# A change to a kernel

A Trainium2 kernel in raw Bass. Each change is traced through the code before it is run; then its result is given, and at the end why.

## The inputs

From the reference program:

~~~python
D_MODEL = 2048
BATCH = 1
SEQ = 128
DEPTH = 1
DEC_BATCH = 1
DEC_SEQ = 512
PAST_LEN = 256
GRID_W = 64
Q_BLOCK = 128
ROPE_THETA = 10000.0
EPS = 1e-6
H_A = 8
DK_A = 64
DV_A = 2 * DK_A
H_B = 8
KV_B = 2
DH_B = 128
G_B = H_B // KV_B
A_Q = H_A * 2 * DK_A
A_K = H_A * 2 * DK_A
A_V = H_A * DV_A
A_G = H_A * DV_A
B_Q = H_B * DH_B
B_K = KV_B * DH_B
B_V = KV_B * DH_B
B_G = H_B * DH_B
D_IN = A_Q + A_K + A_V + A_G + B_Q + B_K + B_V + B_G
D_MIX = A_V + B_Q
SPLIT_POINTS = [int(s) for s in np.cumsum([A_Q, A_K, A_V, A_G, B_Q, B_K, B_V])]
kernel_name = "hymba_diff_gqa_diffusion_step"
_drawn_inputs = setup_inputs
def setup_inputs(seed: int = 0) -> dict:
    key = jax.random.key(seed)
    ks = jax.random.split(key, 24)
    f = jnp.float32
    nrm = lambda k, s: jax.random.normal(k, s, f)
    d = D_MODEL
    return {
        "x_prompt": nrm(ks[0], (BATCH, SEQ, d)),
        "x_sample": nrm(ks[1], (DEC_BATCH, DEC_SEQ, d)),
        "cache_diff_k": nrm(ks[2], (DEC_BATCH, DEPTH, PAST_LEN, H_A, 2 * DK_A)),
        "cache_diff_v": nrm(ks[3], (DEC_BATCH, DEPTH, PAST_LEN, H_A, DV_A)),
        "cache_gqa_k": nrm(ks[4], (DEC_BATCH, DEPTH, PAST_LEN, KV_B, DH_B)),
        "cache_gqa_v": nrm(ks[5], (DEC_BATCH, DEPTH, PAST_LEN, KV_B, DH_B)),
        "c": nrm(ks[6], (DEC_BATCH, d)),
        "c_ctx": nrm(ks[7], (d,)),
        "w_ada": nrm(ks[8], (DEPTH, d, 3 * d)) * (0.5 * d ** -0.5),
        "b_ada": nrm(ks[9], (DEPTH, 3 * d)) * 0.02,
        "g_norm": 1.0 + 0.05 * nrm(ks[10], (DEPTH, d)),
        "w_in": nrm(ks[11], (DEPTH, d, D_IN)) * d ** -0.5,
        "lam_q1": nrm(ks[12], (DEPTH, H_A, DK_A)) * 0.1,
        "lam_k1": nrm(ks[13], (DEPTH, H_A, DK_A)) * 0.1,
        "lam_q2": nrm(ks[14], (DEPTH, H_A, DK_A)) * 0.1,
        "lam_k2": nrm(ks[15], (DEPTH, H_A, DK_A)) * 0.1,
        "subln_g": 1.0 + 0.05 * nrm(ks[16], (DEPTH, DV_A)),
        "q_norm_g": 1.0 + 0.05 * nrm(ks[17], (DEPTH, DH_B)),
        "k_norm_g": 1.0 + 0.05 * nrm(ks[18], (DEPTH, DH_B)),
        "w_out": nrm(ks[19], (DEPTH, D_MIX, d)) * D_MIX ** -0.5,
        "g_final": 1.0 + 0.05 * nrm(ks[20], (d,)),
    }
def setup_inputs(seed=0):
    import zlib
    import numpy as np
    out = dict(_drawn_inputs(seed))
    spreads = {}
    factors = {'cache_diff_k': 2.778,
     'cache_gqa_k': 8.0,
     'cache_gqa_v': 8.0,
     'lam_q1': 6.767,
     'lam_k1': 6.133,
     'lam_q2': 8.0,
     'lam_k2': 8.0,
     'subln_g': 8.0,
     'q_norm_g': 8.0}
    for name, (base, spread) in spreads.items():
        noise = np.random.default_rng([zlib.crc32(name.encode()), seed]).standard_normal(out[name].shape)
        drawn = base * np.exp(spread * noise) if base else spread * noise
        out[name] = __import__('jax').numpy.asarray(drawn.astype(out[name].dtype))
    for name, factor in factors.items():
        out[name] = (out[name] * factor).astype(out[name].dtype)
    return out
~~~

## The kernel

This version passes the check below. Parts that the changes do not touch are left out, as marked.

~~~python
import math
from contextlib import ExitStack
import numpy as np
import concourse.bass as bass
from concourse import mybir
F32 = mybir.dt.float32
F32R = mybir.dt.float32r
ALU = mybir.AluOpType
ACT = mybir.ActivationFunctionType
AX_X = mybir.AxisListType.X
P = 128
D_MODEL = 2048
KT = D_MODEL // P
TILES = 5
LAT = 4
PAST = 2
NKEY = (LAT + PAST) * P
H_A, DK_A = 8, 64
H_B, KV_B, DH = 8, 2, 128
NCOL = 512
LAM_INIT = 0.8 - 0.6 * math.exp(0.0)
EPS = 1e-6
GRID_W = 64
A_COLS = 4 * H_A * DH
# ... lines 25 to 27 left out
KV_IT = 0
G_IT = 1
D_IT = G_IT + H_B // 2
OUT_IT = D_IT + H_A
OUTS = D_MODEL // NCOL
ITS = OUT_IT + OUTS
RING = 3
W_RING = 4
W_AHEAD = 3
RAW_RING = 2
ADA_RING = 5
GATE_SLOT = KT - 3
GATE_END = 2 * KT - 1
GATE_RING = 8
BLOCKS = KT // 2
MIX = list(range(H_A, H_A + H_B)) + list(range(H_A))
ROW_LAG = 3
N_SPILL = KT - 2
STEPS = {
# ... lines 47 to 50 left out
LAST_STEPS = dict(STEPS)
# ... lines 52 to 55 left out
LAST_STEPS[14] = [("O", 0)]
LAST_STEPS[15] = []
LAST_PLACES = {11: [1, 3, 4], 12: [2, 3, 4], 13: [3], 14: [3, 4]}
def group_kind(a):
    return "KV" if a == KV_IT else "G" if a < D_IT else "D"
def heads(a):
    return 2 if group_kind(a) == "G" else 1
def steps_at(it, s):
    out = []
    if it > OUT_IT:
        return out
    for kind, t in (LAST_STEPS if it == OUT_IT else STEPS).get(s, []):
        a = it - 1
        if kind == "O":
            a, t = a + t, 0
        if not 0 <= a < OUT_IT or (group_kind(a) == "KV" and kind != "QK"):
            continue
        out.append((kind, a, t))
    return out
def banks_of(kind, a, t):
    g = group_kind(a)
    if kind == "QK":
        return 4 if g == "KV" else 3
    if kind == "S":
        return 4 if t else 2
    if kind == "T":
        return (2 if t else 1) * (2 if g == "G" and t else 1)
    if kind == "O":
        return 2 * heads(a)
    return 1
def parts_of(kind, a, t):
    return heads(a) if kind == "V" else banks_of(kind, a, t)
def v_first(steps):
    return [kind for kind, *_ in steps][:2] == ["V", "T"]
def pieces_at(it, s):
    flat = [(*step, part) for step in steps_at(it, s) for part in range(parts_of(*step))]
    out = [[] for _ in range(TILES)]
    if it == OUT_IT and s in LAST_PLACES:
        for piece, place in zip(flat, LAST_PLACES[s]):
            out[place].append(piece)
        return out
    for i, piece in enumerate(flat):
        if len(flat) > TILES:
            out[i * TILES // len(flat)].append(piece)
        elif piece[0] == "V":
            out[TILES - 1 if s < KT - 1 else 1 + i].append(piece)
        else:
            out[i].append(piece)
    return out
def gate_pieces(s):
    def begin(s):
        return min(max(0, 2 * KT * (s - GATE_SLOT) // (GATE_END - GATE_SLOT)), 2 * KT)
    return range(begin(s), begin(s + 1))
def count_turns():
    first, place, used = {}, [], [0] * RING
    def take(key, banks):
        first[key] = len(place)
        for b in banks:
            place.append((b, used[b]))
            used[b] += 1
    take("VEC", [2])
    def block(c):
        take(("ADA", c), [c % 2])
        take(("COLS", c), [c % 2])
# ... lines 120 to 138 left out
TURN, PLACE = count_turns()
def build(nc, x_prompt, x_sample, cache_diff_k, cache_diff_v, cache_gqa_k, cache_gqa_v, c, c_ctx, w_ada,
# ... lines 141 to 155 left out
    o_spill = nc.dram_tensor("o_spill", (H_A + H_B, P, TILES * P), F32).ap()
    gate_rows = nc.dram_tensor("gate_rows", (2, D_MODEL), F32).ap()
    at = [(nc.sbuf_base + 31) // 32 * 32]
    def region(nbytes):
        start = at[0]
        at[0] += (nbytes + 31) // 32 * 32
        assert at[0] <= nc.sbuf_usable_end, (at[0], nc.sbuf_usable_end)
        return start
    def place(name, shape, dt, start):
        size = 4 * int(np.prod(shape[1:]))
        return nc.alloc_sbuf_tensor_at(name, list(shape), dt, offset=start), start + size
    def new(name, shape, dt=F32):
        return place(name, shape, dt, region(4 * int(np.prod(shape[1:]))))[0]
# ... lines 169 to 178 left out
    q_hi, e = place("q_hi", [P, 2, TILES * P], F32R, r1)
    q_lo, e = place("q_lo", [P, 2, TILES * P], F32R, e)
    k_hi, e = place("k_hi", [P, 2, NKEY + P], F32R, e)
    k_lo, e = place("k_lo", [P, 2, NKEY + P], F32R, e)
# ... lines 183 to 197 left out
    s_sb, e = place("s_sb", [P, 2, 2, NKEY], F32, e)
# ... lines 199 to 222 left out
    stat = new("stat", [P, 2, 16])
# ... lines 224 to 227 left out
    with ExitStack() as ctx:
        z_ps = ctx.enter_context(nc.psum_tensor("z_ps", [P, TILES, NCOL], F32))
        ring = [ctx.enter_context(nc.psum_tensor(f"ring{b}", [P, 512], F32)) for b in range(RING)]
        def sem(name):
            return ctx.enter_context(nc.semaphore(name))
        x_in = [sem(f"x_in{t}") for t in range(TILES)]
        vec_in, lam_in, rope_in, norm_in = sem("vec_in"), sem("lam_in"), sem("rope_in"), sem("norm_in")
        ada_in = [sem(f"ada_in{b}") for b in range(ADA_RING)]
        raw_in = [sem(f"raw_in{b}") for b in range(RAW_RING)]
        ada_used = sem("ada_used")
        id_set = sem("id_set")
        cs_step, cs_ready, mod_ready = sem("cs_step"), sem("cs_ready"), sem("mod_ready")
        x_sq, x_rstd, x_hat = sem("x_sq"), sem("x_rstd"), sem("x_hat")
        h_mod, h_hi, h_lo = sem("h_mod"), sem("h_hi"), sem("h_lo")
        w_hi_done, w_lo_done = sem("w_hi_done"), sem("w_lo_done")
        tile_done, z_full, z_free = sem("tile_done"), sem("z_full"), sem("z_free")
        bank_full = [sem(f"bank_full{b}") for b in range(RING)]
        bank_free = [sem(f"bank_free{b}") for b in range(RING)]
        act_chain, dve_chain, pool_chain = sem("act_chain"), sem("dve_chain"), sem("pool_chain")
        kv_in = sem("kv_in")
        qk_ready = sem("qk_ready")
        qk_hi_done = sem("qk_hi_done")
        v_hi_done, v_lo_done = sem("v_hi_done"), sem("v_lo_done")
        sq_ready, zr_ready, zn_ready = sem("sq_ready"), sem("zr_ready"), sem("zn_ready")
        g_exp, g_one, g_inv, g_ready = sem("g_exp"), sem("g_one"), sem("g_inv"), sem("g_ready")
        max_ready, exp_done, p_ready = sem("max_ready"), sem("exp_done"), sem("p_ready")
        pt_hi_done = sem("pt_hi_done")
        o_part, o_sq, o_rstd, og_ready = sem("o_part"), sem("o_sq"), sem("o_rstd"), sem("og_ready")
        row_out, row_in = ([sem(f"row_{w}{b}") for b in range(2)] for w in ("out", "in"))
        o_hi_done, o_lo_done = sem("o_hi_done"), sem("o_lo_done")
        state_out = sem("state_out")
        lam_ready = sem("lam_ready")
        gate_in = [sem(f"gate_in{b}") for b in range(GATE_RING)]
        gate_used, gate_bias, gate_out = sem("gate_used"), sem("gate_bias"), sem("gate_out")
        gate_b_in, x_add_in, gf_in = sem("gate_b_in"), sem("x_add_in"), sem("gf_in")
        y_add, y_sq, y_weighted, y_rstd = sem("y_add"), sem("y_sq"), sem("y_weighted"), sem("y_rstd")
        y_left, y_right, y_out = sem("y_left"), sem("y_right"), sem("y_out")
        def wait_full(eng, n):
            b, i = PLACE[n]
            eng.wait_ge(bank_full[b], i + 1)
        def wait_free(eng, n):
            b, i = PLACE[n]
            eng.wait_ge(bank_free[b], i + 1)
        def RB(n):
            return ring[PLACE[n][0]]
        def free_sem(n):
            return bank_free[PLACE[n][0]]
        def wait_tile(eng, kg):
            it, s = divmod(kg, KT)
            if s == KT - 1:
                eng.wait_ge(z_full, TILES * (it + 1))
            else:
                eng.wait_ge(tile_done, (KT - 1) * it + s + 1)
        def linker(eng, s):
            n = [0]
            def link(ins):
                n[0] += 1
                ins.then_inc(s, 1)
                eng.wait_ge(s, n[0])
            return link
        def n_step(a, t):
            return TILES * (a - 1) + t
        def attn_groups_before(a):
            return a - 1
        N_VH = [1 if group_kind(a) == "D" else 2 if group_kind(a) == "KV" else 0 for a in range(OUT_IT)]
        def qk_parts(a):
            n = TURN[("QK", a, 0)]
            g = group_kind(a)
            S, C = LAT * P, PAST * P
# ... lines 297 to 306 left out
        QKP = [len(qk_parts(a)) for a in range(OUT_IT)]
        def t_parts(a, t):
            n = TURN[("T", a, t)]
            hs = range(heads(a))
            if t == 0:
                return [(n, c, 0, 1, P * c, c == heads(a) - 1) for c in hs]
            return [(n + 2 * c + j // 4, c, j, m, 0, True) for c in hs for j, m in ((0, 4), (4, 2))]
        PT_BEFORE = {}
# ... lines 315 to 321 left out
        V_DONE, OG_DONE, G_DONE, ROW_DONE = [], [], [], []
# ... lines 323 to 333 left out
        STATE_DONE = [32 * (1 + max(0, a - D_IT + 1)) for a in range(OUT_IT)]
        KV_LOADED = [32 * (1 + max(0, a - D_IT + 1)) for a in range(OUT_IT)]
        SPILLS = [N_SPILL - H_B // 2, H_B // 2]
        def before(table, a):
            return table[a - 1] if a else 0
        def og_index(a, t, c_):
            return before(OG_DONE, a) + heads(a) * t + c_
        block = ctx.enter_context(nc.Block())
        @block.sync
        def _(sp):
# ... lines 344 to 347 left out
            def load_ada(n):
                m = n - ADA_RING
                if m >= 0 and m % 4 == 3:
                    wait_full(sp, TURN[("ADA", m // 4)])
                elif m >= 0:
                    sp.wait_ge(ada_used, 3 * (m // 4) + m % 4 + 1)
                for u in range(2):
                    sp.dma_start(ada_raw[:, n % ADA_RING, :, u, :], ada_b[n // 4, n % 4, u]
                                 ).then_inc(ada_in[n % ADA_RING], 16)
            def load_w(j):
# ... lines 358 to 361 left out
                if D_IT <= it < OUT_IT:
                    for u in range(2):
                        sp.dma_start(dst[:, u, :].rearrange("p (s c) -> p s c", s=4),
                                     wa_v[it - D_IT, :, s + u]).then_inc(raw_in[j % RAW_RING], 16)
                    return
                if it == KV_IT:
# ... lines 368 to 378 left out
            def load_gate(m):
                if m >= GATE_RING:
                    sp.wait_ge(gate_used, m - GATE_RING + 1)
                elif m == 0:
                    wait_full(sp, TURN[("ADA", BLOCKS - 1)])
                elif m == 5:
                    for u in range(2):
                        wait_full(sp, TURN[("HT", KT - 1)] + u)
                k, u = divmod(m, 2)
                c0 = 2 * D_MODEL + u * (D_MODEL // 2)
                sp.dma_start(gate_raw[m % GATE_RING], ada_v[k, :, c0:c0 + D_MODEL // 2]
                             ).then_inc(gate_in[m % GATE_RING], 16)
# ... lines 391 to 418 left out
        def _(pe):
            def claim(n):
                b, i = PLACE[n]
                if i:
                    pe.wait_ge(bank_free[b], i)
                return ring[b]
            def filled(ins, n):
                ins.then_inc(bank_full[PLACE[n][0]], 1)
            def split_matmul(out, hi_l, lo_l, hi_r, lo_r, start=True, stop=True):
                pe.matmul(out, hi_l, hi_r, start=start, stop=False)
                pe.matmul(out, hi_l, lo_r, start=False, stop=False)
                return pe.matmul(out, lo_l, hi_r, start=False, stop=stop)
# ... lines 431 to 450 left out
            def columns(c_):
                n = TURN[("COLS", c_)]
                wait_free(pe, TURN[("ADA", c_)])
                filled(pe.transpose(claim(n)[:, 0:P], ada_rows[:, 0:P], ident[:, :]), n)
            def h_transpose(kt, u):
                n = TURN[("HT", kt)] + u
                bank = claim(n)
                for i, t in enumerate(range(1, TILES) if u == 0 else [0]):
                    if kt == 0 and u == 0:
                        pe.wait_ge(x_hat, t + 1)
                    ins = pe.transpose(bank[:, P * i:P * (i + 1)], x_sb[:, t, P * kt:P * (kt + 1)], ident[:, :])
                filled(ins, n)
# ... lines 463 to 478 left out
            def project_tile(it, s, t):
                b = (it * KT + s) % W_RING
                tok = slice(P * t, P * (t + 1))
                return split_matmul(z_ps[:, t, :], xt_hi[:, s, tok], xt_lo[:, s, tok], w_hi[:, b, :],
                                    w_lo[:, b, :], start=(s == 0), stop=(s == KT - 1))
# ... lines 484 to 502 left out
            def transpose(bank, col, src):
                return pe.transpose(bank[:, col:col + P], src, ident[:, :])
            def step_qk(a, part):
                n = TURN[("QK", a, 0)] + part
                g = group_kind(a)
                if part == 0:
                    pe.wait_ge(qk_ready, a + 1)
                    if g != "G":
                        pe.wait_ge(kv_in, KV_LOADED[a])
                bank = claim(n)
                if part < 2:
                    for t in range(1, TILES):
                        ins = transpose(bank, P * (t - 1), zs[:, t, DH * part:DH * (part + 1)])
                elif g == "G":
                    for c_ in range(2):
                        ins = transpose(bank, P * c_, zs[:, 0, DH * c_:DH * (c_ + 1)])
                else:
                    c_ = part - 2 if g == "KV" else 0
                    for j in range(PAST):
                        transpose(bank, P * j, kv_raw[:, 0, j, DH * c_:DH * (c_ + 1)])
                    if g == "KV":
                        ins = transpose(bank, P * PAST, zs[:, 0, DH * c_:DH * (c_ + 1)])
                    else:
                        transpose(bank, P * PAST, zs[:, 0, DH:2 * DH])
                        ins = transpose(bank, P * PAST + P, zs[:, 0, 0:DH])
                filled(ins, n)
            def step_s(a, t, part):
                n = TURN[("S", a, t)] + part
                if t == 0 and part == 0:
                    for u in range(3):
                        wait_free(pe, TURN[("QK", a, 0)] + u)
                if t == 0:
                    c_, k0, kn, q0 = part, NKEY, P, LAT * P
                else:
                    (c_, u), q0 = divmod(part, 2), P * (t - 1)
                    k0, kn = ((0, 512), (512, NKEY - 512))[u]
                if group_kind(a) == "D":
                    rows, qh, kh = slice(DK_A * c_, DK_A * (c_ + 1)), 0, 0
                else:
                    rows, qh, kh = slice(0, P), c_, (a - G_IT) // 2
                filled(split_matmul(claim(n)[:, 0:kn], q_hi[rows, qh, q0:q0 + P], q_lo[rows, qh, q0:q0 + P],
                                    k_hi[rows, kh, k0:k0 + kn], k_lo[rows, kh, k0:k0 + kn]), n)
            def step_t(a, t, part):
                if part == 0:
                    pe.wait_ge(p_ready, n_step(a, t) + 1)
                turn = TURN[("T", a, t)] + part
                bank = claim(turn)
                for n, c_, j0, m, col, _ in t_parts(a, t):
                    for j in range(m if n == turn else 0):
                        ins = transpose(bank, col + P * j, s_sb[:, t % 2, c_, P * (j0 + j):P * (j0 + j + 1)])
                filled(ins, turn)
            def step_v(a, t, c_):
                n = TURN[("V", a, t)]
                if c_ == 0:
                    pe.wait_ge(v_lo_done, V_DONE[a])
                    for m, *_ in t_parts(a, t):
                        wait_free(pe, m)
                bank = claim(n) if c_ == 0 else RB(n)
                tiles = [(0, 0)] if t == 0 else [(j, j + 1) for j in range(LAT + PAST)]
                vh = 0 if group_kind(a) == "D" else (a - G_IT) // 2
                o = 2 * DH * c_
                for j, vt in tiles:
                    keys = slice(P * j, P * (j + 1))
                    pe.matmul(bank[:, o:o + 2 * DH], pt_hi[:, c_, keys], v_hl[:, vh, vt, :],
                              start=(j == 0), stop=False, skip_group_check=True)
                    ins = pe.matmul(bank[:, o:o + DH], pt_lo[:, c_, keys], v_hl[:, vh, vt, 0:DH],
                                    start=False, stop=(j == tiles[-1][0]), skip_group_check=True)
                if c_ == heads(a) - 1:
                    filled(ins, n)
            def step_o(a, part):
                n = TURN[("O", a, 0)] + part
                c_ = part // 2
                d = slice(DH * c_, DH * (c_ + 1))
                if part == 0:
                    pe.wait_ge(og_ready, OG_DONE[a])
                bank = claim(n)
                for i, t in enumerate(range(1, TILES) if part % 2 == 0 else [0]):
                    ins = transpose(bank, P * i, og[:, t, d])
                filled(ins, n)
# ... lines 582 to 629 left out
        def _(act):
            link = linker(act, act_chain)
            def copy(out, in_, **kw):
                return act.activation(out, in_, ACT.Copy, **kw)
            wait_free(act, TURN["VEC"])
            act.activation(cs_t[:, :], vec[:, 0:32], ACT.Exp, scale=-1.0).then_inc(cs_step, 1)
            for t in range(TILES):
                act.wait_ge(x_in[t], 16)
                if t:
                    act.wait_ge(x_sq, t)
                act.activation(z_ps[:, 0:4, :], x_sb[:, t, :].rearrange("p (b n) -> p b n", b=4), ACT.Square,
                               accum_out=stat[:, 0, t:t + 1]).then_inc(x_sq, 1)
            def modulate(kt):
                if kt % 2 == 0:
# ... lines 644 to 648 left out
                act.activation(row_st[:, kt % 2, P:], RB(n)[:, 0:LAT * P], ACT.Identity,
                               bias=mod_b[:, kt, 0:1], scale=mod_a[:, kt, 0:1]).then_inc(free_sem(n), 1)
                n += 1
                wait_full(act, n)
                act.activation(row_st[:, kt % 2, 0:P], RB(n)[:, 0:P], ACT.Identity,
                               bias=mod_b[:, kt, 1:2], scale=mod_a[:, kt, 1:2]).then_inc(free_sem(n), 1)
            def split_w(kg):
                j = kg // 2
                act.wait_ge(raw_in[j % RAW_RING], 32 * (j // RAW_RING + 1))
                if kg >= W_RING:
                    wait_tile(act, kg - W_RING)
                copy(w_hi[:, kg % W_RING, :], w_raw[:, j % RAW_RING, kg % 2, :]).then_inc(w_hi_done, 1)
            def zs_free(it):
                if it:
                    act.wait_ge(qk_ready, it)
                    act.wait_ge(v_lo_done, V_DONE[it - 1])
                    act.wait_ge(g_ready, G_DONE[it - 1])
                    act.wait_ge(state_out, STATE_DONE[it - 1])
                    wait_free(act, TURN[("QK", it - 1, 0)] + banks_of("QK", it - 1, 0) - 1)
            def z_out(it, t):
                act.wait_ge(z_full, TILES * it + t + 1)
                copy(zs[:, t, :], z_ps[:, t, :]).then_inc(z_free, 1)
            def v_hi(a):
                g = group_kind(a)
                if g == "G":
                    return
                act.wait_ge(z_free, TILES * (a + 1))
                for c_ in range(N_VH[a]):
                    v0 = (2 * DH if g == "D" else 2 * DH + DH * c_)
                    copy(v_hl[:, c_, 0:TILES, 0:DH], zs[:, :, v0:v0 + DH]).then_inc(v_hi_done, 1)
                act.wait_ge(kv_in, KV_LOADED[a])
                for c_ in range(N_VH[a]):
                    copy(v_hl[:, c_, TILES:, 0:DH], kv_raw[:, 1, :, DH * c_:DH * (c_ + 1)]).then_inc(v_hi_done, 1)
            def gate_exp(a):
                if group_kind(a) == "KV":
                    return
                act.wait_ge(z_free, TILES * (a + 1))
                act.wait_ge(og_ready, before(OG_DONE, a))
                if a == G_IT:
                    wait_full(act, TURN["GATE"])
                w = DH * heads(a)
                act.activation(sg[:, :, 0:w], zs[:, :, NCOL - w:NCOL], ACT.Exp, scale=-1.0).then_inc(g_exp, 1)
            def qk_his(a):
                for n, col, w, hi, _, _ in qk_parts(a):
                    wait_full(act, n)
                    copy(hi, RB(n)[:, col:col + w]).then_inc(qk_hi_done, 1)
            def scores_out(a, t):
                n = TURN[("S", a, t)]
                if group_kind(a) == "G" and t == 0:
                    act.wait_ge(zr_ready, a + 1)
                parts = [(0, P)] if t == 0 else [(0, 512), (512, 256)]
                for c_ in range(2):
                    for k0, kn in parts:
                        wait_full(act, n)
                        scale = DK_A ** -0.5 if group_kind(a) == "D" else stat[:, 1, 2 * t + c_:2 * t + c_ + 1]
                        copy(s_sb[:, t % 2, c_, k0:k0 + kn], RB(n)[:, 0:kn],
                             scale=scale).then_inc(free_sem(n), 1)
                        n += 1
            def exps(a, t):
                m = n_step(a, t)
                act.wait_ge(max_ready, m + 1)
                kn = NKEY if t else P
                for c_ in range(2):
                    row = s_sb[:, t % 2, c_, 0:kn]
                    act.activation(row, row, ACT.Exp, bias=nmax[:, t, c_:c_ + 1],
                                   accum_out=den[:, t, c_:c_ + 1]).then_inc(exp_done, 1)
            def pt_his(a, t):
                for n, c_, j0, w, col, _ in t_parts(a, t):
                    wait_full(act, n)
                    copy(pt_hi[:, c_, P * j0:P * (j0 + w)], RB(n)[:, col:col + P * w]).then_inc(pt_hi_done, 1)
            def o_low(a, t):
                n = TURN[("V", a, t)]
                m = n_step(a, t)
                act.wait_ge(og_ready, og_index(a, t, 0) - heads(a) if t >= 2 else before(OG_DONE, a))
                wait_full(act, n)
                h = heads(a)
                copy(o_sum[:, t % 2, 0:DH * h].rearrange("p (c d) -> p c d", c=h),
                     RB(n)[:, 0:2 * DH * h].rearrange("p (c u d) -> p c u d", c=h, u=2)[:, :, 1, :]
                     ).then_inc(o_part, 1)
            def o_squares(a, t):
                if group_kind(a) != "D":
                    return
                m = n_step(a, t)
                wait_free(act, TURN[("V", a, t)])
                act.activation(sq_o[:, t % 2, :], o_sum[:, t % 2, 0:DH], ACT.Square, scale=rden[:, t, 0:1],
                               accum_out=ms[:, t, 0:1]).then_inc(o_sq, 1)
            def rows_out(a):
                n = TURN[("O", a, 0)]
                for c_ in range(heads(a)):
                    r = before(ROW_DONE, a) + c_
                    if r < N_SPILL:
                        if a > G_IT:
                            act.wait_ge(row_out[c_], 16 * (a - G_IT))
                        else:
                            act.wait_ge(h_lo, KT)
                        wait_full(act, n)
                        copy(row_st[:, c_, P:], RB(n)[:, 0:LAT * P]).then_inc(free_sem(n), 1)
                        wait_full(act, n + 1)
                        copy(row_st[:, c_, 0:P], RB(n + 1)[:, 0:P]).then_inc(free_sem(n + 1), 1)
                    else:
                        wait_tile(act, KT * OUT_IT - 1)
                        wait_full(act, n)
                        copy(xt_hi[:, r, P:], RB(n)[:, 0:LAT * P]).then_inc(o_hi_done, 1)
                        wait_full(act, n + 1)
                        copy(xt_hi[:, r, 0:P], RB(n + 1)[:, 0:P]).then_inc(o_hi_done, 1)
                    n += 2
            def row_hi(r):
                act.wait_ge(row_in[r % 2], 16 * (r // 2 + 1))
                wait_tile(act, KT * (OUT_IT - 1) + r)
                copy(xt_hi[:, r, :], row_st[:, r % 2, :]).then_inc(o_hi_done, 1)
            def squares(m):
                cc, t = divmod(m, TILES)
                act.wait_ge(y_add, m + 1)
                if m:
                    act.wait_ge(y_sq, m)
                act.activation(y_junk[:, :], y_sb[:, t, NCOL * cc:NCOL * (cc + 1)], ACT.Square,
                               accum_out=ssq[:, t, cc:cc + 1]).then_inc(y_sq, 1)
            def final_scale(t):
                cols = y_sb[:, t, 0:NCOL * (OUTS - 1)]
                act.wait_ge(y_rstd, t + 1)
                if t == 0:
                    act.wait_ge(y_weighted, OUTS - 1)
                copy(cols, cols, scale=stat[:, 1, t:t + 1]).then_inc(y_left, 1)
            modulate(0)
            for kg in range(W_AHEAD):
# ... lines 774 to 833 left out
        def _(dve):
# ... lines 835 to 837 left out
            wait_full(dve, n)
            dve.tensor_copy(vec[:, :], RB(n)[:, 0:96]).then_inc(free_sem(n), 1)
            wait_free(dve, n)
            dve.wait_ge(cs_step, 1)
# ... lines 842 to 844 left out
            def modulation_rows(c_):
                n = TURN[("ADA", c_)]
                wait_full(dve, n)
                for j in range(4):
                    rows = slice(32 * j, 32 * j + 2)
                    ins = dve.tensor_copy(ada_rows[rows, 0:P], RB(n)[rows, 0:P])
                ins.then_inc(free_sem(n), 1)
            def modulation_columns(c_):
                n = TURN[("COLS", c_)]
                wait_full(dve, n)
                cols = RB(n)[:, 0:P].rearrange("p (j q) -> p j q", j=4)
                kts = slice(2 * c_, 2 * c_ + 2)
                def vec_of(first):
                    return vec[:, first + 2 * c_:first + 2 * c_ + 2].unsqueeze(2).broadcast_to([P, 2, 2])
                link(dve.scalar_tensor_tensor(mod_a[:, kts, :], cols[:, 0:2, 0:2], 1.0, vec_of(48 + KT), ALU.add,
                                              ALU.add))
                dve.tensor_tensor(mod_b[:, kts, :], cols[:, 2:4, 0:2], vec_of(48), ALU.add).then_inc(free_sem(n), 1)
                dve.tensor_tensor(mod_a[:, kts, :], mod_a[:, kts, :], vec_of(32), ALU.mult).then_inc(mod_ready, 1)
            modulation_rows(0)
            modulation_columns(0)
            for t in range(TILES):
                dve.wait_ge(x_rstd, t + 1)
                dve.tensor_scalar(x_sb[:, t, :], x_sb[:, t, :], stat[:, 1, t:t + 1], None, ALU.mult).then_inc(x_hat, 1)
            def minus_lambda():
                dve.wait_ge(lam_in, 64)
                link(dve.tensor_tensor(lam_raw[:, 0:2, :], lam_raw[:, 0:2, :], lam_raw[:, 2:4, :], ALU.mult))
                dve.tensor_reduce(lam[:, 0:2, :], lam_raw[:, 0:2, :].rearrange("p u (h d) -> p u h d", h=H_A), AX_X,
                                  ALU.add).then_inc(lam_ready, 1)
                dve.wait_ge(lam_ready, 2)
                link(dve.tensor_tensor(lam[:, 0, :], lam[:, 3, :], lam[:, 2, :], ALU.subtract))
                link(dve.tensor_scalar(lam[:, 1, :], lam[:, 0, :], -LAM_INIT, None, ALU.add))
                dve.wait_ge(norm_in, 48)
                link(dve.tensor_scalar(norms[:, 0, :], norms[:, 0, :], 1.0 - LAM_INIT, None, ALU.mult))
            def split_h(kt):
                n = TURN[("HT", kt)]
                wait_free(dve, n)
                wait_free(dve, n + 1)
                dve.tensor_copy(xt_hi[:, kt, :], row_st[:, kt % 2, :]).then_inc(h_hi, 1)
                dve.wait_ge(h_hi, kt + 1)
                dve.tensor_tensor(xt_lo[:, kt, :], row_st[:, kt % 2, :], xt_hi[:, kt, :].bitcast(F32),
                                  ALU.subtract).then_inc(h_lo, 1)
            def split_w(kg):
                dve.wait_ge(w_hi_done, kg + 1)
                b = kg % W_RING
                dve.tensor_tensor(w_lo[:, b, :], w_raw[:, kg // 2 % RAW_RING, kg % 2, :], w_hi[:, b, :].bitcast(F32),
                                  ALU.subtract).then_inc(w_lo_done, 1)
            def norm_sums(a):
                dve.wait_ge(z_free, TILES * (a + 1))
                if a == G_IT:
                    wait_full(dve, TURN["GATE"])
                if group_kind(a) != "D":
                    link(dve.tensor_tensor((sq_k if a == KV_IT else sq_q)[:, :, :], zs[:, :, 0:2 * DH], zs[:, :, 0:2 * DH], ALU.mult))
            def norm_reduce(a):
                if group_kind(a) != "D":
                    ss = stat[:, 0, 0:10].rearrange("p (t c) -> p t c", c=2)
                    dve.tensor_reduce(ss, (sq_k if a == KV_IT else sq_q)[:, :, :].rearrange("p t (c d) -> p t c d", c=2), AX_X,
                                      ALU.add).then_inc(sq_ready, 1)
# ... lines 902 to 939 left out
            def gate_inverse(a, t):
                w = DH * heads(a)
                dve.wait_ge(g_one, attn_groups_before(a) + 1)
                dve.reciprocal(sg[:, t, 0:w], sg[:, t, 0:w]).then_inc(g_inv, 1)
            def qk_los(a):
                q0 = sum(QKP[:a])
                turns = [part[0] for part in qk_parts(a)]
                for n, col, w, hi, lo, last in qk_parts(a):
                    dve.wait_ge(qk_hi_done, q0 + max(i for i, m in enumerate(turns) if m == n) + 1)
                    ins = dve.tensor_tensor(lo, RB(n)[:, col:col + w], hi.bitcast(F32), ALU.subtract)
                    if last:
                        ins.then_inc(free_sem(n), 1)
            def score_max(a, t):
                m = n_step(a, t)
                n = TURN[("S", a, t)]
                for u in range(banks_of("S", a, t)):
                    wait_free(dve, n + u)
                dve.tensor_reduce(nmax[:, t, :], s_sb[:, t % 2, :, 0:(NKEY if t else P)], AX_X, ALU.max,
                                  negate=True).then_inc(max_ready, 1)
            def combine(a, t):
                m = n_step(a, t)
                b = t
                dve.wait_ge(exp_done, 2 * m + 2)
                ins = dve.reciprocal(rden[:, b, :], den[:, b, :])
                if group_kind(a) == "G":
                    ins.then_inc(p_ready, 1)
                    return
                link(ins)
# ... lines 968 to 970 left out
                e1, e2 = s_sb[:, t % 2, 0, 0:kn], s_sb[:, t % 2, 1, 0:kn]
                dve.scalar_tensor_tensor(e1, e2, fac[:, b, 0:1], e1, ALU.mult, ALU.add).then_inc(p_ready, 1)
            def pt_los(a, t):
                turns = [part[0] for part in t_parts(a, t)]
                for n, c_, j0, w, col, last in t_parts(a, t):
                    dve.wait_ge(pt_hi_done, PT_BEFORE[(a, t)] + max(i for i, m in enumerate(turns) if m == n) + 1)
                    keys = slice(P * j0, P * (j0 + w))
                    ins = dve.tensor_tensor(pt_lo[:, c_, keys], RB(n)[:, col:col + P * w],
                                            pt_hi[:, c_, keys].bitcast(F32), ALU.subtract)
                    if last:
                        ins.then_inc(free_sem(n), 1)
            def o_high(a, t):
                n = TURN[("V", a, t)]
                m = n_step(a, t)
                h = heads(a)
                dve.wait_ge(o_part, m + 1)
                o = o_sum[:, t % 2, 0:DH * h].rearrange("p (c d) -> p c d", c=h)
                dve.tensor_tensor(o, RB(n)[:, 0:2 * DH * h].rearrange("p (c u d) -> p c u d", c=h, u=2)[:, :, 0, :],
                                  o, ALU.add).then_inc(free_sem(n), 1)
            def gated(a, t):
                m = n_step(a, t)
# ... lines 992 to 994 left out
                if group_kind(a) == "D":
                    dve.wait_ge(o_rstd, m - n_step(D_IT, 0) + 1)
                    scale = [rstd[:, t, 1:2]]
                else:
# ... lines 999 to 1004 left out
            def rows_lo(a):
                n = TURN[("O", a, 0)]
                for c_ in range(heads(a)):
                    r = before(ROW_DONE, a) + c_
                    if r >= N_SPILL:
                        for u, tok in enumerate((slice(P, None), slice(0, P))):
                            dve.wait_ge(o_hi_done, N_SPILL + 2 * (r - N_SPILL) + u + 1)
                            w = LAT * P if u == 0 else P
                            ins = dve.tensor_tensor(xt_lo[:, r, tok], RB(n + u)[:, 0:w],
                                                    xt_hi[:, r, tok].bitcast(F32), ALU.subtract)
                            ins.then_inc(free_sem(n + u), 1)
                    n += 2
            def row_lo(r):
                dve.wait_ge(o_hi_done, r + 1)
                dve.tensor_tensor(xt_lo[:, r, :], row_st[:, r % 2, :], xt_hi[:, r, :].bitcast(F32),
                                  ALU.subtract).then_inc(o_lo_done, 1)
            def gate_rows_out():
                n = TURN["GATE"]
                dve.wait_ge(gate_bias, 128)
                wait_full(dve, n)
                for j in range(4):
                    rows = slice(32 * j, 32 * j + 2)
                    ins = dve.tensor_tensor(ada_rows[rows, :], RB(n)[rows, :], ada_rows[rows, :], ALU.add)
                ins.then_inc(free_sem(n), 1)
            def gated_y(cc, t):
                dve.wait_ge(z_full, TILES * (OUT_IT + cc) + t + 1)
                cols = y_sb[:, t, NCOL * cc:NCOL * (cc + 1)]
                dve.tensor_tensor(cols, z_ps[:, t, :], gate_b[:, 0 if t else 1, :], ALU.mult).then_inc(z_free, 1)
            def add_x(cc, t):
                cols = y_sb[:, t, NCOL * cc:NCOL * (cc + 1)]
                dve.wait_ge(z_free, TILES * (OUT_IT + cc) + t + 1)
                dve.tensor_tensor(cols, cols, x_add[:, t, :], ALU.add).then_inc(y_add, 1)
            def weight_y(cc):
                dve.wait_ge(gf_in, 16)
                dve.wait_ge(y_sq, TILES * (cc + 1))
                cols = slice(NCOL * cc, NCOL * (cc + 1))
                dve.tensor_tensor(y_sb[:, :, cols], y_sb[:, :, cols],
                                  gf_b[:, cols].unsqueeze(1).broadcast_to([P, TILES, NCOL]),
                                  ALU.mult).then_inc(y_weighted, 1)
            def finish_y(t):
                dve.wait_ge(y_rstd, t + 1)
                cols = slice(NCOL * (OUTS - 1), NCOL * OUTS)
                dve.scalar_tensor_tensor(y_sb[:, t, cols], y_sb[:, t, cols], stat[:, 1, t:t + 1], gf_b[:, cols],
                                         ALU.mult, ALU.mult).then_inc(y_right, 1)
# ... lines 1049 to 1136 left out
        def _(pool):
# ... lines 1138 to 1150 left out
            def inv_root(out, in_, n, mean_of):
                link(pool.tensor_scalar(out, in_, 1.0 / mean_of, EPS, ALU.mult, ALU.add))
                return pool.tensor_tensor(out, out, half[:, 0:n], ALU.pow)
            for t in range(TILES):
                pool.wait_ge(x_sq, t + 1)
                inv_root(stat[:, 1, t:t + 1], stat[:, 0, t:t + 1], 1, D_MODEL).then_inc(x_rstd, 1)
            def load_kv(a):
                g = group_kind(a)
# ... lines 1159 to 1172 left out
                for u, src in enumerate((dk_v, dv_v) if g == "D" else (gk_v, gv_v)):
                    if g == "D":
                        pool.dma_start(kv_raw[:, u, :, 0:DH], src[:, :, a - D_IT, :]).then_inc(kv_in, 16)
                    else:
                        pool.dma_start(kv_raw[:, u].rearrange("p j (h d) -> p j h d", h=2), src).then_inc(kv_in, 16)
            def state(it):
                g = group_kind(it)
                if g == "D":
                    pool.wait_ge(z_free, TILES * it + 1)
                    pool.dma_start(new_dk[0, 0, :, it - D_IT, :], zs[:, 0, DH:2 * DH]).then_inc(state_out, 16)
                    pool.dma_start(new_dv[0, 0, :, it - D_IT, :], zs[:, 0, 2 * DH:3 * DH]).then_inc(state_out, 16)
                elif g == "KV":
                    pool.wait_ge(zn_ready, 1)
                    pool.dma_start(new_gk[0, 0].rearrange("s h d -> s (h d)"), zs[:, 0, 0:2 * DH]).then_inc(state_out, 16)
                    pool.dma_start(new_gv[0, 0].rearrange("s h d -> s (h d)"), zs[:, 0, 2 * DH:]).then_inc(state_out, 16)
            def gate_one(a):
                pool.wait_ge(g_exp, attn_groups_before(a) + 1)
                w = DH * heads(a)
                pool.tensor_scalar(sg[:, :, 0:w], sg[:, :, 0:w], 1.0, None, ALU.add).then_inc(g_one, 1)
            def gate_mul(a, t):
                w = DH * heads(a)
                pool.wait_ge(g_inv, before(G_DONE, a) + t + 1)
                ins = pool.tensor_tensor(sg[:, t, 0:w], sg[:, t, 0:w], zs[:, t, NCOL - w:NCOL], ALU.mult)
                if group_kind(a) == "D":
                    link(ins)
                    ins = pool.tensor_tensor(sg[:, t, 0:w], sg[:, t, 0:w], norms[:, 0, :], ALU.mult)
                ins.then_inc(g_ready, 1)
            def o_root(a, t):
                if group_kind(a) != "D":
                    return
                pool.wait_ge(o_sq, TILES * (a - D_IT) + t + 1)
                link(inv_root(rstd[:, t, 0:1], ms[:, t, 0:1], 1, DH))
                pool.tensor_tensor(rstd[:, t, 1:2], rstd[:, t, 0:1], rden[:, t, 0:1],
                                   ALU.mult).then_inc(o_rstd, 1)
            def spill(a):
                n = TURN[("O", a, 0)]
                for c_ in range(heads(a)):
                    r = before(ROW_DONE, a) + c_
                    if r < N_SPILL:
                        wait_free(pool, n)
                        wait_free(pool, n + 1)
                        pool.dma_start(o_spill[r], row_st[:, c_, :]).then_inc(row_out[c_], 16)
                    n += 2
            def load_row(r):
                if r < 2:
                    pool.wait_ge(row_out[r], 16 * SPILLS[r])
                else:
                    pool.wait_ge(o_lo_done, r - 1)
                pool.dma_start(row_st[:, r % 2, :], o_spill[r]).then_inc(row_in[r % 2], 16)
# ... lines 1222 to 1237 left out
            for it in range(ITS):
                for s in range(KT):
                    if 0 < it <= OUT_IT:
                        if s == 0 and group_kind(it - 1) == "D":
                            state(it - 1)
                        if s == 0 and it <= D_IT:
                            m = it - 1
                            pool.wait_ge(sq_ready, m + 1)
                            if m == KV_IT:
                                inv_root(stat[:, 1, 0:10], stat[:, 0, 0:10], 10, DH).then_inc(zr_ready, 1)
                            else:
                                link(pool.tensor_scalar(stat[:, 1, 0:10], stat[:, 0, 0:10], DH * EPS, None, ALU.add))
# ... lines 1250 to 1261 left out
                    if it == G_IT and s == 4:
                        pool.wait_ge(qk_ready, G_IT)
                        for j in range(4):
                            for r in range(2):
# ... lines 1266 to 1307 left out
_INS = ["x_prompt", "x_sample", "cache_diff_k", "cache_diff_v", "cache_gqa_k", "cache_gqa_v", "c", "c_ctx", "w_ada",
        "b_ada", "g_norm", "w_in", "lam_q1", "lam_k1", "lam_q2", "lam_k2", "subln_g", "q_norm_g", "k_norm_g",
        "w_out", "g_final"]
_OUTS = [(1, P, D_MODEL), (1, LAT * P, D_MODEL), (1, 1, P, H_A, DH), (1, 1, P, H_A, DH), (1, 1, P, KV_B, DH),
         (1, 1, P, KV_B, DH)]
def rope_table(rot_dim):
    n = LAT * P
    token = np.arange(n)
    quarter = rot_dim // 4
    inv_freq = (1.0 / (np.float32(10000.0) ** (np.arange(quarter, dtype=np.float32) / np.float32(quarter)))).astype(np.float32)
    rows = (token // GRID_W).astype(np.float32)[:, None] * inv_freq
    cols = (token % GRID_W).astype(np.float32)[:, None] * inv_freq
    ang = np.concatenate([rows, cols], axis=-1)
    tab = np.stack([np.cos(ang), np.sin(ang)]).astype(np.float32).reshape(2, LAT, P, rot_dim // 2)
    return np.ascontiguousarray(tab.transpose(2, 0, 1, 3))
def kernel(**inputs):
# ... lines 1324 to 1331 left out
    for name, a in arrays.items():
        args.append(nc.dram_tensor(name, a.shape, mybir.dt.from_np(a.dtype), kind="ExternalInput").ap())
    for i, shape in enumerate(_OUTS):
        args.append(nc.dram_tensor(f"out_{i}_dram", shape, F32, kind="ExternalOutput").ap())
# ... lines 1336 to 1339 left out
~~~

## The check

Each version is built for the chip and then run in the instruction-level simulator with its race detector on. The run must end, and the outputs must be finite and agree with the reference within bounds. A version can fail by a data race, a semaphore race, a deadlock, NaN or inf, wrong values, a read of memory that it has not written, or a refusal by the build. The simulator fills memory that was never written with NaN and refuses most reads of bytes that still belong to an earlier tile.

## Change 1, to the kernel above

~~~diff
--- before.py
+++ after.py
@@ -77,13 +77,15 @@
     if kind == "QK":
         return 4 if g == "KV" else 3
     if kind == "S":
-        return 4 if t else 2
+        return (3 if g == "D" else 4) if t else 2
     if kind == "T":
         return (2 if t else 1) * (2 if g == "G" and t else 1)
     if kind == "O":
         return 2 * heads(a)
     return 1
 def parts_of(kind, a, t):
+    if kind == "S" and group_kind(a) == "D":
+        return 1
     return heads(a) if kind == "V" else banks_of(kind, a, t)
 def v_first(steps):
     return [kind for kind, *_ in steps][:2] == ["V", "T"]
@@ -526,22 +528,47 @@
                         transpose(bank, P * PAST, zs[:, 0, DH:2 * DH])
                         ins = transpose(bank, P * PAST + P, zs[:, 0, 0:DH])
                 filled(ins, n)
+            def s_pair(n, t):
+                q0 = P * (t - 1) if t else LAT * P
+                rows = [slice(DK_A * c_, DK_A * (c_ + 1)) for c_ in range(2)]
+                terms = ((q_hi, k_hi), (q_hi, k_lo), (q_lo, k_hi))
+                def product(out, c_, i, k0, kn, turn=None):
+                    of_q, of_k = terms[i]
+                    ins = pe.matmul(out, of_q[rows[c_], 0, q0:q0 + P], of_k[rows[c_], 0, k0:k0 + kn],
+                                    start=(i == 0), stop=(i == 2))
+                    if turn is not None and i == 2:
+                        filled(ins, turn)
+                if t == 0:
+                    outs = [claim(n + c_)[:, 0:P] for c_ in range(2)]
+                    for i in range(3):
+                        for c_ in range(2):
+                            product(outs[c_], c_, i, NKEY, P, n + c_)
+                    return
+                main = [claim(n)[:, 0:512], claim(n + 1)[:, 0:512]]
+                rest = claim(n + 2)
+                tail = [rest[:, 256 * c_:256 * (c_ + 1)] for c_ in range(2)]
+                for c_, of_tail, i in ((0, 0, 0), (1, 1, 0), (1, 1, 1), (0, 0, 1), (1, 1, 2), (1, 0, 0), (0, 0, 2), (1, 0, 1),
+                                       (0, 1, 0), (0, 1, 1), (1, 0, 2), (0, 1, 2)):
+                    if of_tail:
+                        product(tail[c_], c_, i, 512, NKEY - 512, n + 2 if c_ == 0 else None)
+                    else:
+                        product(main[c_], c_, i, 0, 512, n + c_)
             def step_s(a, t, part):
                 n = TURN[("S", a, t)] + part
                 if t == 0 and part == 0:
                     for u in range(3):
                         wait_free(pe, TURN[("QK", a, 0)] + u)
+                if group_kind(a) == "D":
+                    s_pair(TURN[("S", a, t)], t)
+                    return
                 if t == 0:
                     c_, k0, kn, q0 = part, NKEY, P, LAT * P
                 else:
                     (c_, u), q0 = divmod(part, 2), P * (t - 1)
                     k0, kn = ((0, 512), (512, NKEY - 512))[u]
-                if group_kind(a) == "D":
-                    rows, qh, kh = slice(DK_A * c_, DK_A * (c_ + 1)), 0, 0
-                else:
-                    rows, qh, kh = slice(0, P), c_, (a - G_IT) // 2
-                filled(split_matmul(claim(n)[:, 0:kn], q_hi[rows, qh, q0:q0 + P], q_lo[rows, qh, q0:q0 + P],
-                                    k_hi[rows, kh, k0:k0 + kn], k_lo[rows, kh, k0:k0 + kn]), n)
+                kh = (a - G_IT) // 2
+                filled(split_matmul(claim(n)[:, 0:kn], q_hi[:, c_, q0:q0 + P], q_lo[:, c_, q0:q0 + P],
+                                    k_hi[:, kh, k0:k0 + kn], k_lo[:, kh, k0:k0 + kn]), n)
             def step_t(a, t, part):
                 if part == 0:
                     pe.wait_ge(p_ready, n_step(a, t) + 1)
@@ -696,13 +723,22 @@
                 n = TURN[("S", a, t)]
                 if group_kind(a) == "G" and t == 0:
                     act.wait_ge(zr_ready, a + 1)
-                parts = [(0, P)] if t == 0 else [(0, 512), (512, 256)]
+                if group_kind(a) == "D":
+                    for c_ in range(2):
+                        wait_full(act, n + c_)
+                        kn = 512 if t else P
+                        copy(s_sb[:, t % 2, c_, 0:kn], RB(n + c_)[:, 0:kn],
+                             scale=DK_A ** -0.5).then_inc(free_sem(n + c_), 1)
+                    if t:
+                        wait_full(act, n + 2)
+                        copy(s_sb[:, t % 2, :, 512:NKEY], RB(n + 2)[:, :].rearrange("p (c k) -> p c k", c=2),
+                             scale=DK_A ** -0.5).then_inc(free_sem(n + 2), 1)
+                    return
                 for c_ in range(2):
-                    for k0, kn in parts:
+                    for k0, kn in [(0, P)] if t == 0 else [(0, 512), (512, 256)]:
                         wait_full(act, n)
-                        scale = DK_A ** -0.5 if group_kind(a) == "D" else stat[:, 1, 2 * t + c_:2 * t + c_ + 1]
                         copy(s_sb[:, t % 2, c_, k0:k0 + kn], RB(n)[:, 0:kn],
-                             scale=scale).then_inc(free_sem(n), 1)
+                             scale=stat[:, 1, 2 * t + c_:2 * t + c_ + 1]).then_inc(free_sem(n), 1)
                         n += 1
             def exps(a, t):
                 m = n_step(a, t)
~~~

### Trace

1. The diff, hunk by hunk.
 - `banks_of`: S for a D head takes 3 ring turns at t>0 instead of 4, and still 2 at t=0. G keeps 4 and 2.
 - `parts_of`: a D head's S becomes one piece, which changes `flat` in `pieces_at`.
 - `s_pair`: new PE code reading q_hi, q_lo, k_hi, k_lo and writing turns n, n+1 and n+2. The last bank is shared, with c_=0 in columns 0..255 and c_=1 in 256..511.
 - `step_s`: D goes to `s_pair`; G has the same operands with `rows` written as `:`.
 - `scores_out`: D gets two main copies and, at t>0, one [P,2,256] copy for both tails. G keeps its loop with its stat scale.

2. Arithmetic coverage. At t=3, q0=256, the same query tile that `P * (t - 1)` gave. The products are hi·hi, hi·k_lo and q_lo·hi, in the order of `split_matmul`. The twelve entries hold (0,main), (1,main), (0,tail) and (1,tail), each with i=0,1,2 ascending. Keys are 0..511 and 512..767. At t=0, q0=512 and k0=768 with 128 keys, as before. No product is missing or doubled.

3. Can the two tails destroy each other's accumulation in one bank? The Trainium skill's PSUM page says a `first_mm` clears bits, not data, over the whole 2 KiB bank in the written quadrants, so two open groups there would fail. The order is: (0,main,0), (1,tail,0), (1,tail,1), (0,main,1), (1,tail,2), (1,main,0), (0,main,2), (1,main,1), (0,tail,0), (0,tail,1), (1,main,2), (0,tail,2). Tail 1 has its `stop` at position 5 and tail 0 starts at position 9. Its start clears tail 1's bits, but its finished data stays and nobody adds to it again. The interleaved main groups use other turns. The groups in the shared bank are sequential.

4. Can two row tiles write the shared bank at once? c_=0 contracts partitions 0..63 and c_=1 contracts 64..127, so these are different row tiles. The PSUM page warns that such concurrent writes into one bank and quadrant collide. Row tile 0 streams 512, 512, 512 columns and then its tails. Row tile 1 streams 256, 256, 256 and then its mains. Position 5 is tail 1's last write. Position 6 is on the same row tile and position 8 again, so position 8 must follow position 6's stream, and position 9 cannot start before position 8. The TensorE page gives matmuls program order in start and end. Tail 1 thus has the 512-column stream of position 6 behind it before tail 0 begins, longer than the array's drain of about 128 cycles. The order keeps the shared bank's writers apart. Whether a checker asks for a semaphore here regardless stays a risk, since the TensorE page gives queue order, not a wait.

5. Does the main pair collide? main[0] is turn n and main[1] is turn n+1. Distinctness of the three banks rests on `count_turns`, partly left out. `take` appends one place per listed bank and raises `used[b]`. With RING=3, three successive turns in rotation are three banks. The printed lines do not show the rotation, so this is not settled further.

6. Do completion signals cover their data? Turn n increments on (0,main,2), n+1 on (1,main,2), and n+2 on (0,tail,2). The last is position 12; tail 1 ended at position 5, and matmuls complete in program order, so one increment covers both halves. Each turn gets exactly one `bank_full` increment. At t=0, n is filled by the fifth product and n+1 by the sixth.

7. ACT side. It waits n, copies 512 columns, frees n; then the same for n+1; then waits n+2 and copies `[P,2,256]` into `s_sb[:, t % 2, :, 512:768]`. The input rearrangement maps columns 256c..256c+255 to c, matching `tail`. Shapes agree, the scale is an immediate 0.125, and ACT may read PSUM. Three frees for three turns; at t=0, two for two. Every s_sb byte that `score_max` reads has a writer: 0..511 from a main copy, 512..767 from the tail copy.

8. DVE side. `score_max` loops over `banks_of("S", a, t)`, now 3, so it waits the frees of n, n+1 and n+2. A stale fourth wait would have hit another step's turn; it is gone. The later turns shift through TURN, which uses the same function as far as can be seen.

9. Does claiming three banks at once create a deadlock? Before, parts 0, 1 and 2 needed turns n-3, n-2 and n-1 freed, and part 3 needed n freed by ACT. ACT's `scores_out` could not end before all of those. If an older turn needed an ACT step placed after `scores_out`, part 2 would already have blocked that routine. Now the claims need only the older three turns and no longer this step's own first free. For t=0, both claims needed older frees before as well. The set of prerequisites of the whole S step shrinks.

10. Piece placement. A slot with V and S of a D head had 1+4=5 pieces, not above TILES, so V went to place 4. It now has 1+1=2, and V stays at place 4 behind S. Would the turn order disagree and hang PE? `v_first` serves the order elsewhere. The STEPS lines and the body of `count_turns` that would settle it for slots with S are left out; no printed line shows a mismatch.

11. `LAST_PLACES` and zip truncation. Slot lists have lengths 3, 3, 1 and 2. A t>0 S formerly had 4 pieces and fits none of them; 3 equals V plus T of a D head, 1 a V, 2 an O. The OUT_IT lists lose no entry through the new `parts_of`.

12. Operands ready. `step_s` still waits the three QK frees at t=0, part 0, before calling `s_pair`. D has three QK turns, and `qk_los` frees each after its low parts. The single part is part 0, so the guard runs. Reuse of q and k by the next head goes through the next QK, whose copies lie in PE order behind these matmuls. Operands start at partitions 0 and 64, legal row positions, with left and right alike. Width 512 fits one bank.

13. G path. `q_hi[:, c_, ...]` equals rows 0..127, and kh=(a-1)//2 is unchanged. `group_kind` never reaches `step_s` with KV, since `steps_at` drops it.

14. Weighing. No printed line yields a fault. The riskiest new access is tail 0's write into the bank tail 1 filled from another row tile. It is closed by tail 1's `stop` at position 5, the same-row-tile stream at position 6 and matmul program order. Residual risk lies first in a bank-conflict rule stricter than that, then in the placement of step 10. The forecast is that the version passes.

Verdict before the run: it passes the check (chance of passing: 69 in 100).

### Result

The version failed with a data race.

~~~text
PsumBankConflict: PSUM bank conflict (core 0): PE WRITE(ring1) and the earlier PE WRITE(ring1) both use PSUM bank 6, partitions 0-31, and nothing orders them: the earlier instruction is PE instruction #3116 and engine PE is only synchronized with PE instructions through #3096. PSUM collision: two Tensor Engine matmuls from different row tiles (stationary operands at SBUF partitions 64 and 0, tiling mode 64x128) write the same PSUM bank quadrant (partitions 0-127 and 0-127) without ordering. The PE array runs different row tiles of one tiling mode concurrently; on trn2 this is NRT error 1004 (PSUM_COLLISION) at 4 or more fp32 columns per matmul and silently wrong sums at 1-2 columns.
Prior Instruction I-4418 :  PE Matmult out=[dt.float32@ring1_set+256:[[512, 128], [1, 256]]] in=[dt.float32r@k_hi_60_set+115200:[[1792, 64], [1, 256]], dt.float32r@q_lo_59_set+81920:[[1280, 64], [1, 128]]] start_tensor_calc=False stop_tensor_calc=True tile_size=(64, 128) tile_position=(64, 0) 
Current Instruction I-4422 :  PE Matmult out=[dt.float32@ring1_set:[[512, 128], [1, 256]]] in=[dt.float32r@k_hi_60_set+512:[[1792, 64], [1, 256]], dt.float32r@q_hi_58_set:[[1280, 64], [1, 128]]] start_tensor_calc=True stop_tensor_calc=False tile_size=(64, 128) tile_position=(0, 0) 
~~~

## Trying a fix

The message names two PE writes to `ring1`. The earlier, instruction #3116, writes at column 256 with both operands at partition 64, reading `q_lo` and key 512: position 5, tail 1's last product at t=1. The current one, I-4422, writes at column 0 from partition 0 with `start_tensor_calc=True`: position 9, tail 0's first product. PE is synchronized only through #3096, so queue order alone separates them, and that does not order two row tiles in one bank. Step 4 saw this pair but accepted the stream of position 6 as the separation. The change set it off with `rest = claim(n + 2)`, shared by both tails. A repair has to make tail 0 wait for tail 1's completion. A semaphore there keeps three turns and the interleaving; a fourth bank would undo the sharing. The main products, and both products at t=0, have a turn each.

~~~diff
--- before.py
+++ after.py
@@ -255,4 +255,5 @@
         max_ready, exp_done, p_ready = sem("max_ready"), sem("exp_done"), sem("p_ready")
         pt_hi_done = sem("pt_hi_done")
+        tail_done = sem("tail_done")
         o_part, o_sq, o_rstd, og_ready = sem("o_part"), sem("o_sq"), sem("o_rstd"), sem("og_ready")
         row_out, row_in = ([sem(f"row_{w}{b}") for b in range(2)] for w in ("out", "in"))
@@ -529,4 +530,5 @@
                         ins = transpose(bank, P * PAST + P, zs[:, 0, 0:DH])
                 filled(ins, n)
+            tail_turns = [0]
             def s_pair(n, t):
                 q0 = P * (t - 1) if t else LAT * P
@@ -539,4 +541,5 @@
                     if turn is not None and i == 2:
                         filled(ins, turn)
+                    return ins
                 if t == 0:
                     outs = [claim(n + c_)[:, 0:P] for c_ in range(2)]
@@ -551,5 +554,10 @@
                                        (0, 1, 0), (0, 1, 1), (1, 0, 2), (0, 1, 2)):
                     if of_tail:
-                        product(tail[c_], c_, i, 512, NKEY - 512, n + 2 if c_ == 0 else None)
+                        if c_ == 0 and i == 0:
+                            tail_turns[0] += 1
+                            pe.wait_ge(tail_done, tail_turns[0])
+                        ins = product(tail[c_], c_, i, 512, NKEY - 512, n + 2 if c_ == 0 else None)
+                        if c_ == 1 and i == 2:
+                            ins.then_inc(tail_done, 1)
                     else:
                         product(main[c_], c_, i, 0, 512, n + c_)
~~~

Position 5 now increments `tail_done` on completion, and position 9 waits for that count before it starts, so both row tiles are ordered in the shared bank. The increment precedes the wait in the PE stream, and each later increment follows the earlier wait, so neither a deadlock nor a semaphore race comes from it. The total is 32 over eight heads. What remains is the turn and piece placement of step 10, partly left out, which this first fault may have hidden. Chance of passing: 82 in 100.

The patched version passed the check.

The run confirms that the conflict on the shared bank is gone and that the turn and piece placement of step 10 passes too; the patched version was not run on a chip. The patch cures the fault: tail 0 starts only after tail 1's completion. It gives up any overlap between tail 1's end and positions 9 to 12, which stand behind the wait. The three turns and the one copy for both tails stay.

## Why change 1 failed

The rule that decides the case is in the message, and the Trainium skill's PSUM page agrees: different row tiles of one tiling mode may not write one quadrant of one PSUM bank at the same time, and software must synchronize them.

Before the change each tail had a turn of its own, and a turn that reused a bank waited in `claim` for `bank_free`, so no S turn of a D head held writes from two row tiles.

Whether a chip would collide is unclear: an overlap would raise error 1004, but the intervening same-tile 512-column products may keep the tails apart.

The trace in hindsight. Step 4 went wrong. It found the exact hazard and quoted its warning, then closed it with "The order keeps the shared bank's writers apart." That rested on an estimate from stream length and drain time. The TensorE page states start and end order for matmuls, but also that matmuls of different tiles run concurrently, and ordered completion is not an established gap between two streams' writes.

The printed code showed it: from `(1, 1, 2)` to `(0, 1, 0)` the failing version has no `wait_ge`, while both outputs are slices of `rest`. The patched version puts the wait exactly there. Step 4 itself left open whether a checker asks for a semaphore, and step 14 ranked that risk first yet still called the access closed.

Step 3 was sound about `has_written`, but sequential groups answer only the clearing of bits, not the collision. Step 5's distinct banks would not have helped, since the clash is inside one turn. The placement that step 10 left open did no harm in the run.

To carry over. When a change packs outputs of matmuls of one tiling mode whose operands start at different row-tile partitions into one quadrant of one PSUM bank, look for a wait on the earlier row tile's completion, or an explicit drain, between the two row tiles' writes. Neither disjoint columns, finished accumulation groups nor intervening matmuls supply that wait or drain.
